# A change to a kernel

A Trainium2 kernel in raw Bass. Each change is traced through the code before it is run; then its result is given, and at the end why.

## The inputs

From the reference program:

~~~python
D_MODEL = 1024
BATCH = 1
SEQ = 512
DEPTH = 1
DEC_BATCH = 8
DEC_SEQ = 8
PAST_LEN = 4096
PAGE_SIZE = 128
CONV_CH = D_MODEL // 2
CONV_WIDTH = 31
N_HEADS = 8
HEAD_DIM = (D_MODEL // 2) // N_HEADS
ATT_W = N_HEADS * HEAD_DIM
N_IDX_HEADS = 8
IDX_DIM = 64
IDX_TOPK_MAX = 256
Q_BLOCK = 128
N_GROUPS = 4
EXPERTS_PER_GROUP = 8
N_EXPERTS = N_GROUPS * EXPERTS_PER_GROUP
TOP_K_IN_GROUP = 2
D_EXPERT = D_MODEL // 4
PLE_DIM = 256
LN_EPS = 1e-5
DEEPNORM_ALPHA = (2.0 * DEPTH) ** 0.25
DEEPNORM_BETA = (8.0 * DEPTH) ** -0.25
IDX_SCALE = (N_IDX_HEADS * IDX_DIM) ** -0.5
IN_SIZES = (CONV_CH, CONV_CH, ATT_W, ATT_W, ATT_W, N_IDX_HEADS * IDX_DIM, IDX_DIM, N_IDX_HEADS, D_MODEL, D_MODEL)
IN_COLS = sum(IN_SIZES)
IN_SPLITS = tuple(int(c) for c in np.cumsum(IN_SIZES)[:-1])
kernel_name = 'hybrid_conv_dsa_hmoe_deepnorm_step'
~~~

The reference program's inputs, by name, type and shape:

~~~text
x_prompt: float32 [1, 512, 1024]
x_sample: float32 [8, 8, 1024]
cache_k: float32 [1, 320, 128, 8, 64]
cache_v: float32 [1, 320, 128, 8, 64]
cache_kidx: float32 [1, 320, 128, 64]
state_conv: float32 [1, 8, 30, 512]
page_table: int32 [8, 32]
p_prompt: float32 [1, 1, 512, 256]
p_sample: float32 [1, 8, 8, 256]
ln0_g: float32 [1024]
ln0_b: float32 [1024]
w_in: float32 [1, 1024, 5192]
b_gate: float32 [1, 2048]
conv_w: float32 [1, 31, 512]
conv_b: float32 [1, 512]
lnc_g: float32 [1, 512]
lnc_b: float32 [1, 512]
w_conv_out: float32 [1, 512, 1024]
w_attn_out: float32 [1, 512, 1024]
w_o: float32 [1, 1024, 1024]
ln1_g: float32 [1, 1024]
ln1_b: float32 [1, 1024]
w_rg: float32 [1, 1024, 4]
b_rg: float32 [1, 4]
w_re: float32 [1, 1024, 32]
b_re: float32 [1, 32]
w_eg: float32 [1, 32, 1024, 256]
w_eu: float32 [1, 32, 1024, 256]
w_ed: float32 [1, 32, 256, 1024]
w_pg: float32 [1, 1024, 1024]
w_pp: float32 [1, 256, 1024]
ln2_g: float32 [1, 1024]
ln2_b: float32 [1, 1024]
~~~

## The kernel

This version passes the check below. Parts that the changes do not touch are left out, as marked.

~~~python
from contextlib import ExitStack
import numpy as np
import concourse.bass as bass
from concourse import mybir
F32 = mybir.dt.float32
I32 = mybir.dt.int32
U32 = mybir.dt.uint32
ALU = mybir.AluOpType
ACT = mybir.ActivationFunctionType
AX = mybir.AxisListType
P = 128
D = 1024
KC = D // P
NP = 512
NB, NQ = 8, 8
# ... lines 16 to 20 left out
NT = len(TILES)
# ... lines 22 to 25 left out
PAGES, PG, NPOOL = 32, 128, 320
# ... lines 27 to 47 left out
WSLOTS = 3
# ... lines 49 to 314 left out
def schedule():
    jobs = []
    jobs += [("vec",)]
    def turned(i, *pages):
        return [("kxT", i, p, s) for p in pages for s in range(2)]
# ... lines 320 to 322 left out
    jobs += [("sc", i, c, b) for c in range(4) for b in range(4) for i in range(2)]
# ... lines 324 to 336 left out
    jobs += [("ktok", t) for t in range(NT)] + [("qtok",)]
    for g in range(2):
        jobs += [("v", g, t) for t in range(PT)]
    jobs += [("vS", 0)]
    jobs += [job for gate in GATES[:3] for job in gate]
    jobs += [("offs",)]
    jobs += ATTENTION
    jobs += [("pT", t) for t in range(NT)]
    for t in range(NT):
        steps = [("wo", g, t) for g in WO_ORDER] if t < PT else [("woS", i) for i in range(2)]
        jobs += steps[:len(steps) // 2] + ([("lroot", t - 1)] if t else []) + steps[len(steps) // 2:]
        jobs += [("x1T", t - 1, 0), ("x1T", t - 1, 1)] if t else []
        jobs += [("rt", t - 2)] if t > 1 else []
    jobs += [("rt", NT - 2), ("pg", 0, 0), ("pg", 0, 1), ("lroot", NT - 1), ("pg", 0, 2), ("pg", 0, 3)]
    jobs += [("x1T", NT - 1, 0), ("x1T", NT - 1, 1), ("rt", NT - 1)]
    for pair in range(2):
        jobs += [("pg", 2, t) for t in range(PT)] + [("rank",)] if pair else []
        jobs += [("pg", 2 * pair + 1, t) for t in range(PT)] + [("pgS", pair)]
        jobs += [("pp", 2 * pair + i, t) for i in range(2) for t in range(NT)]
    return jobs
JOBS = schedule()
RINGED = [j for j in JOBS if j[0] not in MICRO]
NUM = {j: n for n, j in enumerate(RINGED)}
TURN = {}
for _j in JOBS:
    for _t in range({"T": 2, "PT": 1}.get(_j[0], 0)):
        TURN[_j + (_t,)] = len(TURN)
def after(*job):
    return NUM[job] + 1
TKINDS = ("pi", "qk", "cbP", "cbS", "abP", "abT", "wo", "woS", "pg", "pgS", "pp")
PAIRED = [("woS", 0), ("woS", 1), ("pgS", 0), ("pgS", 1)]
TNUM = {}
for _j in RINGED:
    if _j[0] in TKINDS:
        TNUM[_j] = len(TNUM)
TJOBS = list(TNUM)
LATE = {j: n for n, j in enumerate(j for j in TJOBS if j[0] in ("wo", "woS", "pg", "pgS", "pp"))}
TAKEN_AT = {}
for _j in TJOBS:
    if _j[0] != "qk":
        TAKEN_AT[_j] = len(TAKEN_AT) + 1
LN_ORDER = [PT] + list(range(PT))
WGROUPS = ([(C_KI, 72, ("kw", PT), ("kw", PT - 1)), (C_QI, GW, ("qiS", 0), ("qiP", 0, 1)), (C_QI + GW, GW, ("qiT", 0), ("qiP", 1, 1))]
           + [(at + g * GW, GW, (kind + "P", g, 0), (kind + "S", g, 1))
              for kind, at, n in (("b", C_B, 2), ("a", C_A, 2), ("k", C_K, 2), ("q", C_Q, 2), ("gc", C_GC, 4), ("ga", C_GA, 4)) for g in range(n)]
           + [(C_V + g * GW, GW, ("v", g, 0), ("vS", 0)) for g in range(2)]
           + [(g * GW, GW, ("cbP", g, 0), ("cbS", g, 1), "w_conv_out") for g in range(4)]
           + [(g * GW, 2 * GW, ("abP", g, 0), ("abP", g + 1, 1), "w_attn_out") for g in (0, 2)]
           + [(g * GW, GW, ("wo", g, 0), ("woS", WO_ORDER.index(g) // 2), "w_o") for g in range(3)]
           + [(g * GW, GW, ("pg", g, 0), ("pgS", g // 2), "w_pg") for g in range(4)]
           + [(g * GW, GW, ("pp", g, 0), ("pp", g, NT - 1), "w_pp") for g in range(4)])
WGROUPS.sort(key=lambda group: NUM[group[2]])
LAST_USE = [NUM[group[3]] for group in WGROUPS]
assert LAST_USE == sorted(LAST_USE)
GROUP_OF = {}
for _n, _g in enumerate(WGROUPS):
    _kind = _g[2][0]
    GROUP_OF[{"kw": ("ki",), "qiT": ("qi", 1)}.get(_kind, (_kind.rstrip("PS"),) + _g[2][1:2])] = _n
WKINDS = ("qiP", "kiP", "kw", "bP", "bS", "aP", "aS", "kP", "kS", "qP", "qS", "v", "gcP", "gcS", "gaP", "gaS",
          "cbP", "cbS", "abP", "abS", "wo", "pg", "pp")
def group_of(job):
    kind = job[0]
    if kind in ("kiP", "kw"):
        return GROUP_OF[("ki",)]
    if kind in ("abP", "abS"):
        return GROUP_OF[("ab", job[1] // 2 * 2 if kind == "abP" else 2 * job[1])]
    return GROUP_OF[(kind.rstrip("PS"), job[1])]
CHUNKS = [(0, 80), (80, 160), (160, 224), (224, TOPS)]
MAP_AT = {1: 21, 2: 46}
CLEN = PRE + NP + NB * (PRE + NQ) - PRE
PRODUCTS = {}
_beside = RINGED[NUM[("bP", 1, 0)]:NUM[("offs",)]]
_pace = sum(cost(_j) for _j in _beside) / (PCONV * CW + 0.5)
_n, _due = 0, 0.0
for _j in _beside:
    _due += cost(_j) / _pace
    _take = min(int(_due), PCONV * CW - _n)
    PRODUCTS[_j] = range(_n, _n + _take)
    _n += _take
    _due -= _take
# ... lines 417 to 423 stand in the diff
    n = WSLOTS
    for k in range((NGR - BY_VECTOR) * GQ):
        g, j = divmod(k, GQ)
        at = place[("KQ", BY_VECTOR + g - 1, j)] if g else place[("QK", BY_VECTOR - 1)]
        while place[RINGED[LAST_USE[n - WSLOTS]]] < at:
            n += 1
        before[n].append(k)
    return before
QUERIES_BEFORE = query_loads()
def hold(eng, passed, signal, value):
    eng.wait_ge(signal, value)
    eng.sem_inc(passed, 1)
def program(nc, I, O, S):
    ctx = ExitStack()
    with ctx:
        KB = 256
        arena = ctx.enter_context(nc.sbuf_tensor("arena", [P, 207 * KB + 128], F32))
        top = [0]
        def view(at, shape):
            n = int(np.prod(shape))
            ap = arena[:, at:at + n]
            if len(shape) == 2:
                ap = ap.rearrange("p (a b) -> p a b", b=shape[1])
            elif len(shape) == 3:
                ap = ap.rearrange("p (a b c) -> p a b c", b=shape[1], c=shape[2])
            elif len(shape) == 4:
                ap = ap.rearrange("p (a b c d) -> p a b c d", b=shape[1], c=shape[2], d=shape[3])
            return ap
        def take(*shape):
            at = top[0]
            top[0] += (int(np.prod(shape)) + 7) // 8 * 8
            assert top[0] <= 207 * KB + 128, (shape, top[0] / KB)
            return view(at, shape)
        def sem(name):
            return ctx.enter_context(nc.semaphore(name))
        cst = take(CONST.shape[1])
        C = {k: cst[:, a:a + n] for k, (a, n) in CCOL.items()}
        ident = C["ident"]
        st = take(2, 6)
        mv = take(4)
        sm = take(16)
        mv8 = take(8)
        um = take(4, 4)
        gate = take(NT, 2)
        ht_at = top[0]
        hT = take(KC, N)
        wring = take(WSLOTS, KC, GW)
        x_at = top[0]
        mixT = take(KC, N)
        glu = take(CC, PRE + NP + NB * (PRE + NQ))
        gluP = glu[:, :, 0:PRE + NP]
        gluS = glu[:, :, PRE + NP:].rearrange("p c (b r) -> p c b r", b=NB)
        convo = take(CC, N)
        ki_at = top[0]
        kiT = [take(4, PAGES, PG // 2), view(ki_at - 4 * PAGES * PG // 2, (4, PAGES, PG // 2))]
        assert ki_at - 4 * PAGES * PG // 2 >= x_at + 2 * P * HD // KXP
        q_at = top[0]
        qT = take(CC, N)
        kT = take(CC, N)
        vtok = take(NT, H * HD)
        qiT = take(CC, NP)
        kiP = take(NP)
        xt = view(q_at, (2, D))
        ht = view(q_at + 2 * D, (NT, D))
        lng = view(q_at + 7 * D, (D,))
        lnb = view(q_at + 8 * D, (D,))
        qi_rows = view(q_at + 9 * D, (GW,))
        assert 9 * D + GW <= 2 * CC * N + NT * H * HD + CC * NP + NP
        kt_at = top[0]
        ktok = take(2, H * HD)
        qiS = take(NB, H, NQ)
        kiS = take(NS)
        kw = take(NT, 72)
        cvec = take(CC, 34)
        bgate = take(16)
        work_at = top[0]
        work = take(WORK)
        rel_at = top[0]
        rel = take(2, 2, 512)
        w2 = take(NB, 32)
# ... lines 504 to 510 left out
        pti = take(PAGES).bitcast(I32)
# ... lines 512 to 545 left out
        assert q_at + 2 * CC * N <= q_at + KC * N
        oT = view(q_at + 2 * CC * N + NT * H * HD, (CC, N))
        lng1 = view(q_at, (D,))
        lnb1 = view(q_at + D, (D,))
        ctok = view(x_at + KC * N + 9 * P, (2, 512))
        brow = view(x_at + KC * N + 9 * P + 1024, (2, GW))
        csig = view(x_at + KC * N + 9 * P + 1024, (2, CC, P))
        def region(at, end):
            at = [at]
            def get(*shape):
                a = at[0]
                at[0] += int(np.prod(shape))
                assert at[0] <= end, (shape, at[0], end)
                return view(a, shape)
            return get
        ra = region(x_at, ki_at)
        rb = region(q_at + 2 * D, b_end)
        rk_ = region(ki_at + NT * D, q_at)
        eset = [ra(3 * KC * F), rb(3 * KC * F), rb(3 * KC * F)]
        w_at = x_at - WSLOTS * KC * GW
        over_up = [view(ht_at + i * 2 * KC * F, (KC, 2, F)) for i in range(2)]
        over_down = view(ht_at + 4 * KC * F, (FC, D))
        assert ht_at + KC * N == w_at and 5 * KC * F <= KC * N + WSLOTS * KC * GW
        wo3 = view(ki_at + NT * D, (KC, GW))
        def wide_slot(i):
            return wring[:, i].rearrange("p k c -> p (k c)").rearrange("p (k c) -> p k c", k=CC)
        def up_weights(e):
            return e[:, 0:2 * KC * F].rearrange("p (k h c) -> p k h c", k=KC, h=2)
        def down_weights(e):
            return e[:, 2 * KC * F:].rearrange("p (c d) -> p c d", c=FC)
        xg = ra(XR, 512)
        ys_at = q_at + 2 * D + 6 * KC * F
        rb(3, D)
        ys = view(ys_at, (YR, 512))
        rc = region(ys_at, ys_at + 3 * D)
        xT = rk_(3, 4, P)
        sig = rk_(P)
        act_ = rk_(P)
        hid = rk_(2, P)
        hidT = rk_(2, P)
        cmp_ = rk_(NOVER, NE)
        in_block = xT.rearrange("p a b c -> p (a b c)")[:, 0:2 * NT * NBLK].rearrange("p (n b) -> p n b", b=NBLK)
        in_place = xT.rearrange("p a b c -> p (a b c)")[:, 2 * NT * NBLK:2 * NT * (NBLK + BLK)].rearrange("p (n i) -> p n i", i=BLK)
        pT = rb(PLE // P, N)
        ptok = ra(NT - 1, PLE)
        ptoks = view(x_at + 3 * KC * F, (PLE,))
        wr = rb(KC, NG + NE)
        br = rb(NG + NE)
        rl = rc(NT, NG + NE)
        r1 = rc(NT, NG + NE)
        r2 = rc(NT, NG + NE)
        rr = [rc(NT) for _ in range(12)]
        member = C["qrow"][:, 0:3 * NT * NE].rearrange("p (a t e) -> p a t e", a=3, t=NT)
        ranks = rc((NT + 1) * NE)
        blocks = rc(4, NE)
        over = rk_(NT, NE)
        table = rb(NOVER)
        turns = rb(NOVER + 2)
        again = rb(3, NOVER)
        widx = rb(2, NOVER).bitcast(I32)
        slots = rb(2, NT).bitcast(I32)
        pairid = rb(2, NT).bitcast(I32)
        plist = rb(NBLK)
        prows = rb(NBLK)
        slist = rb(NBLK).bitcast(I32)
        glist = rb(NBLK).bitcast(I32)
        beside = rb(2, GW)
        half_of = rc(2, 2, NT).bitcast(U32)
        halff = rc(2, 2 * NT)
        pidf = rc(2 * NT)
        pgk = rc(NT, GW)
        ytok = view(x_at, (NT, 2, D))
        assert x_at + NT * 2 * D <= ki_at
        spot = view(tbuf_at, (NT, 2, P))
        assert 6 * D <= 3 * KC * F + 3 * D
        def handed(job, width, rows):
            if job in LATE:
                half = LATE[job] % (2 * TR)
                return tbuf[0:rows, half // 2, half % 2 * GW:half % 2 * GW + width]
            return tbuf[0:rows, TNUM[job] % TR, 0:width]
        PS = [ctx.enter_context(nc.psum_tensor(f"ps{i}", [P, 512], F32)) for i in range(8)]
        ident_in = sem("ident_in")
        const_in = sem("const_in")
        norm_in = sem("norm_in")
        vec_in = sem("vec_in")
        x_in = [sem("x_in0"), sem("x_in1")]
        norm_step = sem("norm_step")
        h_ready = sem("h_ready")
        var_ready = sem("var_ready")
        root_ready = sem("root_ready")
        h_out = [sem("h_out0"), sem("h_out1")]
        w_in_ = [sem(f"w_in{i}") for i in range(WSLOTS)]
        full = sem("full")
        drained = sem("drained")
        pages_in = sem("pages_in")
        kx_in = [sem(f"kx_in{i}") for i in range(KXS)]
        kxi_ready = sem("kxi_ready")
        z_ready = sem("z_ready")
        w2_ready = sem("w2_ready")
        summed = sem("summed")
        st_out = sem("st_out")
        kt_out = [sem("kt_out0"), sem("kt_out1")]
        taken = sem("taken")
        glu_ready = sem("glu_ready")
        nc_out = sem("nc_out")
        lists_ready = sem("lists_ready")
        bias_ready = sem("bias_ready")
        qs_ready = sem("qs_ready")
        qz_clear = sem("qz_clear")
        qz_ready = sem("qz_ready")
        vpad_ready = sem("vpad_ready")
        max_ready = sem("max_ready")
        exp_done = sem("exp_done")
        p_ready = sem("p_ready")
        prod_ready = sem("prod_ready")
        conv_add = sem("conv_add")
        page_ready = sem("page_ready")
        hot_step = sem("hot_step")
        row_ready = sem("row_ready")
        conv_ready = sem("conv_ready")
        conv_dve = sem("conv_dve")
        cnorm_ready = sem("cnorm_ready")
        csilu_ready = sem("csilu_ready")
        idx_ready = sem("idx_ready")
        k_in = [sem(f"k_in{j}") for j in range(GQ)]
        v_in = [sem(f"v_in{j}") for j in range(GQ)]
        q_out = sem("q_out")
        qb_in = [sem(f"qb_in{j}") for j in range(GQ)]
        kq_mul = sem("kq_mul")
        kq_done = sem("kq_done")
        ps_clear = sem("ps_clear")
        k_turned = sem("k_turned")
        k_act = sem("k_act")
        lg_full = sem("lg_full")
        bmax_ready = sem("bmax_ready")
        bexp_done = sem("bexp_done")
        pv_done = sem("pv_done")
        om_ready = sem("om_ready")
        ot_full = sem("ot_full")
        os_ready = sem("os_ready")
        hres_in = sem("hres_in")
        wo3_in = sem("wo3_in")
        x1_ready = sem("x1_ready")
        x1_out = sem("x1_out")
        stdone = sem("stdone")
        ln_in = sem("ln_in")
        p_in = sem("p_in")
        wr_in = sem("wr_in")
        router_ready = sem("router_ready")
        rexp_done = sem("rexp_done")
        member_ready = sem("member_ready")
        table_ready = sem("table_ready")
        glist_ready = sem("glist_ready")
        xg_clear = sem("xg_clear")
        up_in = [sem(f"up_in{i}") for i in range(3)]
        down_in = [sem(f"down_in{i}") for i in range(3)]
        over_up_in = [sem("over_up_in0"), sem("over_up_in1")]
        over_down_in = sem("over_down_in")
        xg_in = [sem(f"xg_in{i}") for i in range(XR)]
        xt_full = sem("xt_full")
        xt_drained = sem("xt_drained")
        u_full = sem("u_full")
        s_done = sem("s_done")
        a_done = sem("a_done")
        hid_ready = sem("hid_ready")
        y_full = sem("y_full")
        ht_full = sem("ht_full")
        ht_drained = sem("ht_drained")
        y_act = sem("y_act")
        y_out = [sem(f"y_out{i}") for i in range(YR)]
        ln2_in = sem("ln2_in")
        pairs_ready = sem("pairs_ready")
        plist_full = sem("plist_full")
        yt_in = [sem(f"yt_in{i}") for i in range(NT)]
        y_ready = sem("y_ready")
        spot_ready = sem("spot_ready")
        sum_full = sem("sum_full")
        spread_ready = sem("spread_ready")
        deviation_ready = sem("deviation_ready")
        out_done = sem("out_done")
        passed = {e: sem(f"{e}_passed") for e in ("pool", "pe", "act", "dve", "sp")}
        block = ctx.enter_context(nc.Block())
        @block.sync
        def _(sp):
            sp.dma_start(pgi, I["pt_cols"]).then_inc(pages_in, 16)
            sp.dma_start(xt[0:NS, 0, :], I["x_sample"]).then_inc(x_in[0], 16)
            sp.dma_start(cst[:, 0:P], I["const"][:, 0:P]).then_inc(ident_in, 16)
            sp.dma_start(lng, I["ln0_g"].rearrange("(a d) -> a d", a=1).to_broadcast([P, D])).then_inc(norm_in, 16)
            sp.dma_start(lnb, I["ln0_b"].rearrange("(a d) -> a d", a=1).to_broadcast([P, D])).then_inc(norm_in, 16)
            def load_x(i):
                t = LN_ORDER[i]
                at, rows = TILES[t]
                src = I["x_prompt"][at:at + rows, :] if t < PT else I["x_sample"]
                sp.dma_start(xt[0:rows, i % 2, :], src).then_inc(x_in[i % 2], 16)
            def load_w(n):
                if n >= WSLOTS:
                    sp.wait_ge(full, LAST_USE[n - WSLOTS] + 1)
                at, cols = WGROUPS[n][:2]
                if len(WGROUPS[n]) == 4:
                    src = I["w_in"].rearrange("(p k) c -> p k c", k=KC)
                elif WGROUPS[n][4] == "w_pg":
                    src = I["w_pg"].rearrange("(p k) c -> p k c", k=KC)
                else:
                    src = I[WGROUPS[n][4]].rearrange("(k p) c -> p k c", p=P)
                slot = wide_slot(n % WSLOTS) if cols > GW else wring[:, n % WSLOTS, 0:src.shape[1], 0:cols]
                sp.dma_start(slot, src[:, :, at:at + cols]).then_inc(w_in_[n % WSLOTS], 16)
            def load_expert(e):
# ... lines 753 to 762 stand in the diff
                at, rows = TILES[t]
                sp.wait_ge(h_ready, i + 1)
                sp.dma_start(S["h"][at:at + rows, :], ht[0:rows, i, :]).then_inc(h_out[i % 2], 16)
                if i + 2 < NT:
                    load_x(i + 2)
            sp.dma_start(O["conv_s"][:, 0:PRE - NQ, :], I["state"].rearrange("(b r) c -> b r c", b=NB)[:, NQ:, :]).then_inc(stdone, 16)
            def load_queries(k):
                n = BY_VECTOR * GQ + k
                if k == 0:
                    sp.wait_ge(q_out, 16)
                    sp.wait_ge(lg_full, BY_VECTOR)
                if k >= GQ:
                    sp.wait_ge(kq_mul, k - GQ + 1)
                sp.dma_start(qb[:, k % GQ, :], S["q"][n:n + 1, :].to_broadcast([P, H * HD])).then_inc(qb_in[k % GQ], 16)
            for n in range(WSLOTS, len(WGROUPS)):
                for k in QUERIES_BEFORE[n]:
                    load_queries(k)
                if WGROUPS[n][2] == ("wo", 0, 0):
                    sp.wait_ge(full, after("cbS", 3, 1))
                    sp.dma_start(ptok, I["p_prompt"].rearrange("(t p) c -> p t c", p=P)).then_inc(p_in, 16)
                    sp.dma_start(ptoks[0:NS], I["p_sample"]).then_inc(p_in, 16)
                if WGROUPS[n][2] == ("wo", 1, 0):
                    sp.wait_ge(pv_done, NGR)
                    sp.dma_start(wo3, I["w_o"].rearrange("(k p) c -> p k c", p=P)[:, :, 3 * GW:]).then_inc(wo3_in, 16)
                    for i in range(2):
                        sp.wait_ge(h_out[i], 16 * (3 - i))
                    for t, (at, rows) in enumerate(TILES):
                        sp.dma_start(hres[0:rows, t, :], S["h"][at:at + rows, :]).then_inc(hres_in, 16)
                if WGROUPS[n][2] == ("pg", 0, 0):
                    sp.wait_ge(taken, TAKEN_AT[("abP", 3, 1)])
                    sp.wait_ge(st_out, 32 * NT)
                    sp.dma_start(lng1, I["ln1_g"].rearrange("(a d) -> a d", a=1).to_broadcast([P, D])).then_inc(ln_in, 16)
                    sp.dma_start(lnb1, I["ln1_b"].rearrange("(a d) -> a d", a=1).to_broadcast([P, D])).then_inc(ln_in, 16)
                    sp.dma_start(wr, I["w_r"].rearrange("(p k) c -> p k c", k=KC)).then_inc(wr_in, 16)
                    sp.dma_start(br, I["b_r"].rearrange("(a d) -> a d", a=1).to_broadcast([P, NG + NE])).then_inc(wr_in, 16)
                    sp.dma_start(pairid, I["pairid"]).then_inc(wr_in, 16)
                    for t in range(PT - 1):
                        sp.wait_ge(x1_ready, t + 1)
                        sp.dma_start(S["x1"][t * P:t * P + P, :], hres[:, t, :]).then_inc(x1_out, 16)
                    for m in range(n, n + WSLOTS):
                        load_w(m)
                    for t in range(PT - 1, NT):
                        at, rows = TILES[t]
                        sp.wait_ge(x1_ready, t + 1)
                        sp.dma_start(S["x1"][at:at + rows, :], hres[0:rows, t, :]).then_inc(x1_out, 16)
                    sp.wait_ge(full, after("woS", 1))
                    for e in range(3):
                        load_expert(e)
                    sp.dma_start(lng1, I["ln2_g"].rearrange("(a d) -> a d", a=1).to_broadcast([P, D])).then_inc(ln2_in, 16)
                    sp.dma_start(lnb1, I["ln2_b"].rearrange("(a d) -> a d", a=1).to_broadcast([P, D])).then_inc(ln2_in, 16)
                if not PG0 <= n < PG0 + WSLOTS:
                    load_w(n)
            for e in range(3, NE):
                sp.wait_ge(y_full, POS[("base", e - 3)] + 1)
                load_expert(e)
            def load_y(t):
                at, rows = TILES[t]
                sp.dma_start(ytok[0:rows, t].rearrange("p j d -> p (j d)"),
                             S["ypair"].rearrange("(n j) d -> n (j d)", j=2)[at:at + rows, :]).then_inc(yt_in[t], 16)
            sp.wait_ge(y_full, NBLK)
            for i in range(YR):
                sp.wait_ge(y_out[i], 16 * ((NBLK - i + YR - 1) // YR))
            for t in range(NT):
                load_y(t)
            for t in range(NT):
                at, rows = TILES[t]
                sp.wait_ge(y_ready, t + 1)
                sp.dma_start(O["y_p"][at:at + rows, :] if t < PT else O["y_s"], hres[0:rows, t, :]).then_inc(out_done, 16)
            sp.wait_ge(out_done, 16 * NT)
            sp.wait_ge(stdone, 16)
            sp.wait_ge(nc_out, 16 * (NB + 1))
            for t in range(2):
                sp.wait_ge(h_out[t], 16 * (3 - t))
            sp.wait_ge(kt_out[0], 48)
            sp.wait_ge(kt_out[1], 32)
        @block.gpsimd
        def _(pl):
            nc.gpsimd.memset(bias, 0.0).then_inc(vpad_ready, 1)
            nc.gpsimd.memset(qz, 0.0).then_inc(qz_clear, 1)
            pl.wait_ge(pages_in, 16)
            src = I["cache_kidx"].rearrange("a (j r) d -> (a j) (r d)", j=KXP)
            for i in range(2):
                for j in range(KXP):
# ... lines 846 to 849 left out
                    if m >= KXS:
                        o = m - KXS
                        pl.wait_ge(full, after("kxT", o // KXP, o % KXP, 1))
# ... lines 853 to 855 left out
            pl.wait_ge(full, after("sc", 1, 3, 3))
# ... lines 857 to 909 left out
            def gather_half(g, j, half, landed):
                n = g * GQ + j
                for t in range(2):
                    pl.indirect_dma_start(unit_rows[:, 2 * j + t, half * H * HD:(half + 1) * H * HD], None,
                                          I["cache_kv"].rearrange("n (h d) -> (n h) d", h=2),
# ... lines 915 to 932 left out
            def load_over_up(k):
# ... lines 934 to 937 left out
                pl.indirect_dma_start(over_up[k % 2].rearrange("p k h c -> p (k h c)"), None, I["w_gu"],
                                      bass.IndirectOffsetOnAxis(ap=widx[:, 0, k:k + 1], axis=0),
                                      bounds_check=NE * P - 1, oob_is_err=False).then_inc(over_up_in[k % 2], 16)
            def load_over_down(k):
                if k:
                    pl.wait_ge(y_full, POS[("over", OVERS[k - 1])] + 1)
                pl.indirect_dma_start(over_down.rearrange("p c d -> p (c d)"), None, I["w_dn"],
# ... lines 945 to 978 left out
        def _(pe):
# ... lines 980 to 984 left out
            def group(job):
                if job in GROUP_AT:
                    n = GROUP_AT[job]
                    pe.wait_ge(w_in_[n % WSLOTS], 16 * (n // WSLOTS + 1))
                if job[0] in WKINDS and job[:2] != ("wo", 3):
                    group.slot = group_of(job) % WSLOTS
# ... lines 991 to 1007 left out
            def slot_of(kind, g):
                return wring[:, GROUP_OF[(kind, g)] % WSLOTS, :, 0:GW]
            pairs = []
            def head_sums(c, b):
                pe.wait_ge(drained, after("sc", 1, c, b))
# ... lines 1013 to 1090 left out
            for job in JOBS:
# ... lines 1092 to 1256 left out
                elif kind == "qiS":
                    pe.wait_ge(drained, after("hT", PT, 1))
                    pe.wait_ge(w_in_[GROUP_OF[("qi", 1)] % WSLOTS], 16)
# ... lines 1260 to 1279 left out
                elif kind == "kxT":
# ... lines 1281 to 1287 left out
                elif kind == "sc":
                    i, c, b = a
                    if job == ("sc", 0, 0, 0):
                        pe.wait_ge(drained, after("kxT", 1, KXP - 1, 1))
# ... lines 1292 to 1428 left out
        def _(act):
            act.dma_start(vec_rows[0:34, 0, :], I["cvec"]).then_inc(vec_in, 16)
            act.dma_start(vec_rows[0:16, 1, 0:P], I["b_gate"].rearrange("(r c) -> r c", c=P)).then_inc(vec_in, 16)
# ... lines 1432 to 1488 left out
            for job in JOBS:
# ... lines 1490 to 1504 left out
                if job in ROOT_BEFORE:
                    i = ROOT_BEFORE[job]
# ... lines 1507 to 1537 left out
                elif kind == "kxT":
# ... lines 1539 to 1542 left out
                elif kind == "sc":
# ... lines 1544 to 1664 left out
                ins.then_inc(drained, 1)
                if kind == "rt" and a[0] == NT - 1:
                    for n_ in range(2):
                        act.wait_ge(router_ready, n_ + 2)
                        v = r1[:, :, 0:NG] if n_ == 0 else r2[:, :, 0:EG]
                        nc.scalar.activation(v, v, ACT.Exp).then_inc(rexp_done, 1)
                if kind == "qk" and a[0] >= 1:
                    exponentials(a[0] - 1)
                if kind == "qk" and a[0] == UNITS - 1:
                    exponentials(UNITS - 1)
                if kind == "ncP":
                    act.wait_ge(drained, n + 1)
                    act.dma_start(O["conv_p"], ktok[0:PRE, 1, :]).then_inc(nc_out, 16)
                    for b in range(NB):
                        act.dma_start(O["conv_s"][b, PRE - NQ:PRE, :], ktok[b * NQ:(b + 1) * NQ, 0, :]).then_inc(nc_out, 16)
                if kind == "vec":
                    for s in range(2):
                        act.dma_start(ktok[0:120, s, :], I["state"][120 * s:120 * s + 120, :]).then_inc(vec_in, 16)
                for m in PRODUCTS.get(job, ()):
                    conv_product(m)
                if kind == "kw":
                    act.wait_ge(drained, n + 1)
                    dst = O["kidx_p"][at:at + rows, :] if a[0] < PT else O["kidx_s"]
                    act.dma_start(dst, kw[0:rows, a[0], 0:64]).then_inc(st_out, 16)
                if kind == "ktok":
                    at = TILES[t][0]
                    act.wait_ge(drained, n + 1)
                    dst = O["k_p"][at:at + rows, :] if t < PT else O["k_s"]
                    act.dma_start(dst, ktok[0:rows, t % 2, :]).then_inc(kt_out[t % 2], 16)
                if kind == "qtok":
                    act.wait_ge(drained, n + 1)
                    act.dma_start(S["q"], score[0:NS, :]).then_inc(q_out, 16)
                if kind == "v" and a[0] == 1:
                    at, rows = TILES[a[1]]
                    act.wait_ge(drained, n + 1)
                    act.dma_start(O["v_p"][at:at + rows, :], vtok[0:rows, a[1], :]).then_inc(st_out, 16)
                if kind == "vS":
                    act.wait_ge(drained, n + 1)
                    act.dma_start(O["v_s"], vtok[0:NS, PT, :]).then_inc(st_out, 16)
            def sigmoid_act(p):
                act.wait_ge(u_full, p + 1)
                if p:
                    act.wait_ge(a_done, p)
                nc.scalar.activation(sig, PS[2 + p % 2][:, 0:P], ACT.Sigmoid).then_inc(s_done, 1)
            def rows_act(p):
                act.wait_ge(y_full, p + 1)
                if p >= YR:
                    act.wait_ge(y_out[p % YR], 16 * (p // YR))
                nc.scalar.activation(ys[:, p % YR, :], PS[5 + p % 2][:, :], cp).then_inc(y_act, 1)
            act.wait_ge(glist_ready, 1)
            for p in range(NBLK):
                sigmoid_act(p)
                if p:
                    rows_act(p - 1)
            rows_act(NBLK - 1)
            for t in range(NT):
                rows = TILES[t][1]
                act.wait_ge(spread_ready, t + 1)
                nc.scalar.activation(um[0:rows, t % 4, 3:4], um[0:rows, t % 4, 2:3], ACT.Sqrt).then_inc(deviation_ready, 1)
        @block.vector
        def _(dve):
            steps = [0]
            def step(ins):
                steps[0] += 1
                ins.then_inc(norm_step, 1)
                dve.wait_ge(norm_step, steps[0])
            def entry_norm(t):
                rows = TILES[LN_ORDER[t]][1]
                x, h = xt[0:rows, t % 2, :], ht[0:rows, t, :]
                dve.wait_ge(x_in[t % 2], 16 * (t // 2 + 1))
                nc.vector.bn_stats(st[0:rows, 0, :], x[:, 0:512])
                step(nc.vector.bn_stats(st[0:rows, 1, :], x[:, 512:1024]))
                step(nc.vector.bn_aggr(mv[0:rows, 0:2], st[0:rows]))
                nc.vector.tensor_scalar(mv[0:rows, 2:3], mv[0:rows, 1:2], EPS, None, ALU.add).then_inc(var_ready, 1)
                dve.wait_ge(root_ready, t + 1)
                step(nc.vector.reciprocal(mv[0:rows, 2:3], mv[0:rows, 3:4]))
                step(nc.vector.tensor_scalar(h, x, mv[0:rows, 0:1], mv[0:rows, 2:3], ALU.subtract, ALU.mult))
                if t == 0:
                    dve.wait_ge(norm_in, 32)
                step(nc.vector.tensor_tensor(h, h, lng[0:rows], ALU.mult))
# ... lines 1745 to 1764 stand in the diff
                dve.wait_ge(summed, 4 * c + 4)
                step(nc.vector.tensor_scalar(work[:, c * 512:(c + 1) * 512], PS[4 + c][:, :], ISC, None, ALU.mult))
# ... lines 1767 to 1772 stand in the diff
                step(V.max(m, work))
                V.max_index(idxu[:, r * 8:r * 8 + 8], m, work)
                step(V.match_replace(work, m, work, TAKEN))
                for c0, c1 in CHUNKS:
                    if c1 == r * 8 + 8:
                        sub = idxu[:, c0:c1]
                        V.tensor_scalar(L[5].bitcast(U32)[:, c0:c1], sub, 63, None, ALU.bitwise_and)
                        step(V.tensor_scalar(L[4].bitcast(U32)[:, c0:c1], sub, 6, None, ALU.logical_shift_right))
                        step(V.tensor_copy(page[:, c0:c1], L[4].bitcast(U32)[:, c0:c1]))
                        n = CHUNKS.index((c0, c1))
                        if n:
                            dve.wait_ge(row_ready, n)
                        V.tensor_tensor(view(hot_at, (PAGES, c1 - c0)), page[:, c0:c1].unsqueeze(1).to_broadcast([P, PAGES, c1 - c0]),
                                        C["pagecol"].unsqueeze(2).to_broadcast([P, PAGES, c1 - c0]), ALU.is_equal).then_inc(page_ready, 1)
                        V.tensor_scalar(key[:, c0:c1], sub, 2.0, C["par"], ALU.mult, ALU.add)
                        step(V.tensor_scalar(L[6][:, c0:c1], L[5].bitcast(U32)[:, c0:c1], 2.0, C["par"], ALU.mult, ALU.add))
            v0, k0, reven = vals[0:NS], key[0:NS], row[0:NS]
            v1, k1, rodd = L[4][0:NS], L[5][0:NS], L[6][0:NS]
            V.tensor_copy(v1, vals[NS:P, ::-1])
            step(V.tensor_copy(k1, key[NS:P, ::-1]))
            c0, c1 = L[3][0:NS], L[7][0:NS]
            V.tensor_tensor(c0, v0, v1, ALU.is_equal)
            step(V.tensor_tensor(c1, k0, k1, ALU.is_lt))
            step(V.tensor_tensor(c0, c0, c1, ALU.mult))
            step(V.tensor_tensor(c1, v0, v1, ALU.is_gt))
            step(V.tensor_tensor(c0, c0, c1, ALU.add))
            dve.wait_ge(row_ready, len(CHUNKS))
            step(V.scalar_tensor_tensor(row, row, float(PG), L[6], ALU.mult, ALU.add))
            step(V.tensor_copy(rodd, row[NS:P, ::-1]))
            step(V.tensor_tensor(reven, reven, rodd, ALU.subtract))
            step(V.tensor_tensor(reven, reven, c0, ALU.mult))
            V.tensor_tensor(rodd, reven, rodd, ALU.add).then_inc(lists_ready, 1)
            step(V.tensor_tensor(k0, k0, k1, ALU.subtract))
            step(V.tensor_tensor(k0, k0, c0, ALU.mult))
            step(V.tensor_tensor(k0, k0, k1, ALU.add))
            dve.wait_ge(vpad_ready, 1)
            V.tensor_scalar(bias[0:NS, 0:TOPS], k0, float(PAST), FAR, ALU.is_ge, ALU.mult)
            step(V.tensor_tensor(newsel[0:NS], k0.unsqueeze(1).to_broadcast([NS, NQ, TOPS]),
                                 C["newkey"][0:NS].unsqueeze(2).to_broadcast([NS, NQ, TOPS]), ALU.is_equal))
            step(V.tensor_reduce(sm[0:NS, 0:NQ], newsel[0:NS], AX.X, ALU.add))
            own = bias[0:NS, TOPS:KEYS]
            step(V.tensor_tensor(own.rearrange("p (b q) -> p b q", b=NB), C["bsel"][0:NS].unsqueeze(2).to_broadcast([NS, NB, NQ]),
                                 sm[0:NS, 0:NQ].unsqueeze(1).to_broadcast([NS, NB, NQ]), ALU.mult))
            V.tensor_scalar(own, own, 1.0, -FAR, ALU.subtract, ALU.mult).then_inc(bias_ready, 1)
            def slot(job, width, rows=P):
                dve.wait_ge(drained, NUM[job] + 1)
                return handed(job, width, rows)
            dve.wait_ge(drained, after("offs"))
            V.tensor_copy(qs, qT[:, :, NP:N]).then_inc(qs_ready, 1)
            V.memset(PS[6][:, :], 0.0).then_inc(ps_clear, 1)
            def spread_queries(g):
                for e in range(2):
                    o = 64 * e
                    V.tensor_copy(qz[o:o + 64, g % 2].rearrange("p n c h -> p n (c h)")[:, :, e::10],
                                  qs[o:o + 64, :, g * GQ:(g + 1) * GQ].rearrange("p c n -> p n c")).then_inc(qz_ready, 1)
            dve.wait_ge(qz_clear, 1)
            dve.wait_ge(qs_ready, 1)
            spread_queries(0)
            spread_queries(1)
            V.tensor_copy(kts[:, :, :, TOPS:], kT[:, :, NP:N].unsqueeze(1).to_broadcast([P, GQ, CC, NS])).then_inc(ps_clear, 1)
            V.tensor_copy(knew, kT[:, :, NP:N]).then_inc(ps_clear, 1)
            def key_products(g, j):
                k = (g - BY_VECTOR) * GQ + j
                if k == 0:
                    dve.wait_ge(lg_full, BY_VECTOR)
                if k >= 2:
                    dve.wait_ge(kq_done, k - 1)
                dve.wait_ge(k_in[j], 32 * (g + 1))
                dve.wait_ge(qb_in[j], 16 * (g - BY_VECTOR + 1))
                p = prods[:, k % 2]
                V.tensor_tensor(p, unit_rows[:, 2 * j:2 * j + 2, 0:H * HD], qb[:, j, :].unsqueeze(1).to_broadcast([P, 2, H * HD]),
                                ALU.mult).then_inc(kq_mul, 1)
                if g >= BY_VECTOR + 2:
                    dve.wait_ge(lg_full, g - 1)
                dve.wait_ge(kq_mul, k + 1)
                V.tensor_reduce(kq[:, g % 2, :, j, :], p.rearrange("p t (h d) -> p t h d", h=H), AX.X, ALU.add).then_inc(kq_done, 1)
            def conv_tap(c, w):
                if w == 0:
                    dve.wait_ge(glu_ready, 1 + 3 * c + 3)
                out = (convo[:, c, 0:NP], convo[:, c, NP:N].rearrange("p (b q) -> p b q", b=NB))
# ... lines 1853 to 1861 left out
            def head_score(t, h):
# ... lines 1863 to 1867 left out
                sc = pbias[t]
                tb = slot(("pi", t, h), w)
                if h == 0:
                    V.tensor_scalar(sc, tb, wi, None, ALU.mult).then_inc(taken, 1)
                else:
                    V.scalar_tensor_tensor(sc, tb, wi, sc, ALU.mult, ALU.add).then_inc(taken, 1)
                dve.wait_ge(taken, TAKEN_AT[("pi", t, h)])
            def select_round(t, r):
                w = (t + 1) * P
                sc = pbias[t]
                if r == 0:
                    step(V.tensor_scalar(sc, sc, ISC, None, ALU.mult))
                    step(V.tensor_tensor(sc[:, w - P:w], sc[:, w - P:w], C["causal"], ALU.add))
                step(V.max(mv8, sc))
                step(V.match_replace(sc, mv8, sc, TAKEN))
# ... lines 1883 to 1913 left out
            for job in VJOBS:
# ... lines 1915 to 1921 left out
                elif kind == "bias":
                    sc = pbias[a[0]]
                    step(V.tensor_scalar(sc, sc, CUT, FAR, ALU.is_gt, ALU.mult))
# ... lines 1925 to 2190 left out
def kernel(**inputs):
# ... lines 2192 to 2196 left out
    arrays = {
# ... lines 2198 to 2201 left out
        "pt_rows": np.tile(np.repeat(pt, NQ, 0), (2, 1)), "pt_cols": pt.reshape(2, P).T,
# ... lines 2203 to 2217 left out
    I = {k: nc.dram_tensor("in_" + k, v.shape, mybir.dt.from_np(v.dtype), kind="ExternalInput").ap() for k, v in arrays.items()}
# ... lines 2219 to 2222 left out
    S = {"x1": nc.dram_tensor("scr_x1", [N, D], F32, kind="Internal").ap(),
         "ypair": nc.dram_tensor("scr_ypair", [2 * N, D], F32, kind="Internal").ap(),
         "h": nc.dram_tensor("scr_h", [N, D], F32, kind="Internal").ap(),
         "q": nc.dram_tensor("scr_q", [NS, H * HD], F32, kind="Internal").ap()}
    program(nc, I, O, S)
# ... lines 2228 to 2234 left out
~~~

## The check

Each version is built for the chip and then run in the instruction-level simulator with its race detector on. The run must end, and the outputs must be finite and agree with the reference within bounds. A version can fail by a data race, a semaphore race, a deadlock, NaN or inf, wrong values, a read of memory that it has not written, or a refusal by the build. The simulator fills memory that was never written with NaN and refuses most reads of bytes that still belong to an earlier tile. The race detector takes semaphore waits and drains, with what follows from them, as order. Queue order serves between TensorE's matmuls and transposes, except in the row-tile case below; on another engine it does not order a compute instruction's write after an earlier compute instruction's read, whatever the distance. It also counts as data races, when nothing orders them, two engines on one PSUM bank and 32-partition quadrant, reads included; two matmuls from different row tiles of one tiling mode into one bank and quadrant; and two Pool instructions in which different Q7 cores both read or both write the same 16 partitions, the cores being counted from each operand's start partition. A wait on an engine's compute instruction covers its earlier compute instructions. Most reads of SBUF or PSUM bytes last written under another tensor's name are refused, padding included.

## Change 1, to the kernel above

~~~diff
--- before.py
+++ after.py
@@ -417,7 +417,7 @@
 assert _n == PCONV * CW
 GROUP_AT = {g[2]: n for n, g in enumerate(WGROUPS)}
 PG0 = GROUP_AT[("pg", 0, 0)]
-ROOT_BEFORE = {("kxT", 0, 0, 0): 0, ("kxT", 0, 7, 0): 1, ("kxT", 1, 2, 0): 2, ("kxT", 1, 5, 0): 3, ("sc", 0, 0, 0): 4}
+ROOT_BEFORE = {("kxT", 0, 0, 0): 0, ("sc", 0, 0, 0): 1, ("sc", 0, 0, 2): 2, ("sc", 0, 1, 0): 3, ("sc", 0, 1, 2): 4}
 def query_loads():
     before = {n: [] for n in range(len(WGROUPS))}
     place = {j: i for i, j in enumerate(JOBS)}
@@ -753,10 +753,10 @@
                 s = e % 3
                 sp.dma_start(eset[s][:, 0:2 * KC * F], I["w_gu"][e * P:(e + 1) * P, :]).then_inc(up_in[s], 16)
                 sp.dma_start(eset[s][:, 2 * KC * F:], I["w_dn"][e * P:(e + 1) * P, :]).then_inc(down_in[s], 16)
-            load_w(0)
-            load_w(1)
+            for n in range(WSLOTS):
+                load_w(n)
             sp.dma_start(cst[:, P:], I["const"][:, P:]).then_inc(const_in, 16)
-            load_w(2)
+            sp.wait_ge(w_in_[WSLOTS - 1], 16)
             load_x(1)
             sp.dma_start(pti, I["pt_rows"]).then_inc(const_in, 16)
             for i, t in enumerate(LN_ORDER):
@@ -1745,20 +1745,18 @@
                 nc.vector.tensor_tensor(h, h, lnb[0:rows], ALU.add).then_inc(h_ready, 1)
             entry_norm(0)
             dve.wait_ge(ident_in, 16)
-            dve.wait_ge(const_in, 32)
+            dve.wait_ge(const_in, 16)
             dve.wait_ge(drained, after("kw", PT))
             nc.vector.tensor_tensor(zsel[0:NS, :].rearrange("p (a h q) -> p a h q", a=2, h=H),
                                     C["qsel"][0:NS, :].rearrange("p (a h q) -> p a h q", a=2, h=H),
                                     kw[0:NS, NT - 1, 64:72].unsqueeze(1).unsqueeze(3).to_broadcast([NS, 2, H, NQ]),
                                     ALU.mult).then_inc(z_ready, 1)
-            entry_norm(1)
             dve.wait_ge(drained, after("wcol"))
             for b in range(NB):
                 nc.vector.tensor_scalar(w2[:, b, :], C["w2mask"][:, b * 32:(b + 1) * 32], wcol[:, b:b + 1], None,
                                         ALU.mult).then_inc(w2_ready, 1)
-            entry_norm(2)
-            entry_norm(3)
-            entry_norm(4)
+            for i in range(1, NT):
+                entry_norm(i)
             dve.wait_ge(drained, after("scnew"))
             step(nc.vector.tensor_tensor(work[:, HALF:], scn, C["newmask"], ALU.add))
             for c in range(4):
@@ -1767,6 +1765,7 @@
             L = [lst[:, i, :] for i in range(8)]
             V = nc.vector
             page, key, row = L[0], L[1], L[2]
+            dve.wait_ge(const_in, 32)
             step(V.tensor_copy(ptf, pti))
             for r in range(TOPS // 8):
                 m = vals[:, r * 8:r * 8 + 8]
~~~

### Trace

1. The hunks in order.
 - `ROOT_BEFORE`: the ACT points for square roots 1 to 4 move from `("kxT", 0, 7, 0)`, `("kxT", 1, 2, 0)`, `("kxT", 1, 5, 0)`, `("sc", 0, 0, 0)` to `("sc", 0, 0, 0)`, `("sc", 0, 0, 2)`, `("sc", 0, 1, 0)`, `("sc", 0, 1, 2)`. Semaphores: `var_ready`, `root_ready`.
 - SP: the three weight loads come first (`wring` slots 0 to 2, `w_in_`), then the constants `cst[:, P:]` on `const_in`. A new wait `sp.wait_ge(w_in_[WSLOTS - 1], 16)` stands before `load_x(1)` and the `pti` load.
 - DVE: the first `const_in` wait drops from 32 to 16; `entry_norm(1)` to `entry_norm(4)` move after the `w2` loop.
 - DVE: `dve.wait_ge(const_in, 32)` is added in front of the `pti` read.

2. The roots and norms: can ACT and DVE now block each other? DVE runs `entry_norm(0)`, waits for `after("kw", PT)`, makes `zsel`, waits for `after("wcol")`, makes the eight `w2` blocks, then does norms 1 to 4. Root 1 holds ACT in front of `("sc", 0, 0, 0)` until DVE has posted `var_ready` for norm 1. DVE needs `wcol` drained first. The position of `wcol` in `JOBS` is left out, but the passing version bounds it: there DVE waited for `wcol` before `entry_norm(2)`, whose root stood before `("kxT", 1, 2, 0)`. Had `wcol` come after that job, ACT would have stopped for ever. So `wcol` precedes the `sc` jobs and root 1 can be met.

3. The `sc` order is `for c ... for b ... for i`, so the jobs run (0,0,0), (1,0,0), (0,0,1), (1,0,1), (0,0,2) and so on. All four new keys are in the list: c=0 b=0, c=0 b=2, c=1 b=0, c=1 b=2, each with i=0. The roots occur in the order 1, 2, 3, 4, the order in which DVE calls the norms. Norm 4 is therefore served before c=2 begins, and the DVE's later `dve.wait_ge(summed, 4 * c + 4)` comes after all norms. Whether some `hT` job of a prompt tile lies before the `sc` jobs stands in lines that are left out; nothing printed shows such a cycle.

4. Loading x: norm 1 needs `x_in[1]` at 16, from `load_x(1)`. SP issues it after `w_in_[2]` reaches 16. `load_w(0)`, `load_w(1)` and `load_w(2)` have n < `WSLOTS`, so none waits on `full`, and the new wait is met by its own DMA. The next increment of `w_in_[2]` comes from group 5, which SP issues much later, after this wait, so this wait has one source of increments. For norm 2, SP waits `h_ready` 1, stores, and calls `load_x(2)` into slot 0; norm 0 has finished with slot 0 by then. Norm 4 takes slot 0 again after `h_ready` 3. The two-slot rotation stays ordered.

5. The first `const_in` wait. Two DMAs increment this semaphore in the printed lines, each by 16:
 `sp.dma_start(cst[:, P:], I["const"][:, P:]).then_inc(const_in, 16)`
 `sp.dma_start(pti, I["pt_rows"]).then_inc(const_in, 16)`
 The old value of 32 needed both in full. The new DVE wait is `dve.wait_ge(const_in, 16)`, meant for the first of the two. Is the first DMA complete before the second can add anything?

6. Between the two issues SP runs `sp.wait_ge(w_in_[WSLOTS - 1], 16)` and `load_x(1)`. The wait is for `load_w(2)`, which is issued before the constants, on another semaphore. Its completion says that slot 2 of `wring` has landed and nothing about `cst[:, P:]`. `load_x(1)` adds no wait. So both `const_in` DMAs can be in flight together.

7. Does the shared SP queue order them? The Trainium skill's DMA page states that completion is not FIFO per issuing engine, and that two DMAs in flight on one semaphore can let a wait pass early, because the later DMA's engine completions fill the count. `pti` has 32 int32 per partition, far fewer bytes than the constants. A count of 16 can be made up of 10 from one and 6 from the other. SP's wait shifts the likely time but creates no ordering edge.

8. Could an earlier DVE wait imply that the constants have landed? DVE passes `x_in[0]` 16, `norm_in` 32 and `ident_in` 16, which belong to other DMAs, and `root_ready`, which ACT's square root raises; `cst[:, 0:P]` is a separate transfer. `drained` for `("kw", PT)` comes after the wait in program order, and no printed line on PE, ACT or SP makes that job follow the constants. Waits on `const_in` in omitted lines cannot be checked. In the printed code the wait at 16 can be met by different increments.

9. What DVE itself reads behind that wait and before the one for 32: `C["qsel"]`, then `C["w2mask"]`, then `C["newmask"]`, all columns of `cst[:, P:]`. If some of the `pti` increments helped to meet the wait, the reads of `C["qsel"]` and `C["w2mask"]` would be unordered with the constants' DMA write. That is a second, dependent fault; the ambiguous wait itself comes first.

10. The late wait `dve.wait_ge(const_in, 32)` stands before `V.tensor_copy(ptf, pti)`. 32 needs both transfers in full, so this read is sound. It does not repair the earlier wait, which has already released three uses of the constants on DVE.

11. The moved norms use `st`, `mv`, `xt` and `ht`. The `w2` loop between norm 0 and norm 1 touches none of these, and each chained norm operation keeps its `step` wait. `norm_in` is still waited for at t=0. No new operand or space appears.

12. Weighing: the root move, the norm move and the reordered loads close on the printed lines, apart from the omitted `hT` placement. The wait for 16 on a semaphore shared by two unordered DMAs exists on every schedule, whatever the timing turns out to be, and ranks above the dependent data race on the constants. The forecast is a semaphore race on `const_in` at the DVE's wait for 16.

Verdict before the run: it fails with a semaphore race (chance of passing: 7 in 100).

### Result

The version failed with a semaphore race.

~~~text
SemaphoreRace: DVE (I-9367) waits for semaphore $101 const_in >= 16, which can be met by SP (I-60) (incremented it to 16) and also by SP (I-63) (incremented it to 32): on hardware the wait may pass after either.
~~~

## Trying a fix

Steps 5 to 8 found this: `const_in` is $101, I-9367 is the DVE's wait for 16, and I-60 and I-63 are the `cst[:, P:]` and `pti` loads. A `const_in` wait before the `pti` load orders them and keeps the total at 32.

~~~diff
--- before.py
+++ after.py
@@ -759,4 +759,5 @@
             sp.wait_ge(w_in_[WSLOTS - 1], 16)
             load_x(1)
+            sp.wait_ge(const_in, 16)
             sp.dma_start(pti, I["pt_rows"]).then_inc(const_in, 16)
             for i, t in enumerate(LN_ORDER):
~~~

SP issues the `pti` load only after the constants' 16 increments, so the second set is ordered after those that the DVE's wait counts. That wait then covers the reads of `C["qsel"]` and `C["w2mask"]`. SP's wait is met by a DMA issued before it, so it adds no cycle; every wait for 32 keeps its meaning. The remaining risk is the moved norms against `hT` jobs in left-out lines, which the first fault may have hidden. A pass is likely. Chance of passing: 88 in 100.

The patched version passed the check.

The pass confirms that waiting on `const_in` before the `pti` load removes the reported race. The patch cures the fault and keeps the change's moves, though the patched version was not run on a chip. It gives up the overlap of the constants with `pti` and holds SP's later queue work behind the constants. A semaphore of its own for `pti`, with the wait for 32 before `V.tensor_copy(ptf, pti)` and any such wait in left-out lines changed to match, would keep that overlap.

## Why change 1 failed

The rule comes from the race message, and the Trainium skill's DMA page agrees: completion is not FIFO per issuing engine, and two DMAs in flight on one semaphore can fill each other's count. Before the change the DVE's first wait was for 32, the full sum, so neither load alone could meet it. A chip is exposed too: DVE could read `C["qsel"]` before the constants land (not run).

The trace in hindsight. The forecast was right. Steps 5 to 7 decided it: two increments of 16, a wait for 16, and no wait on `const_in` between the issues. Step 1 is false in "`entry_norm(1)` to `entry_norm(4)` move after the `w2` loop": norms 2 to 4 already stood there, and only norm 1 moves; the forecast did not rest on it. Steps 2 and 3 leaned on left-out positions of `wcol` and `hT`; the patched version keeps the moved norm and roots and passed, which settles both for the simulator. The dependent fault of step 9, the unordered reads of the constants, is absent from the patched version: SP issues the `pti` load only after the constants have landed, so the DVE's wait for 16 still means the constants' load.

To carry over. When a wait's value is lowered to an early part of a semaphore's total, check that every increment which the wait does not count is ordered after the wait, or after the increments that it does count. A wait on a different semaphore in between does not by itself show that; it does if what raises that semaphore is itself ordered after one of these.
